# A change to a kernel

A Trainium2 kernel in raw Bass. Each change is traced through the code before it is run; then its result is given, and at the end why.

## The inputs

From the reference program:

~~~python
D_MODEL = 1024
BATCH = 1
SEQ = 256
DEPTH = 2
HEAD_DIM = 64
H_SB = 4
H_FOX = 4
H_MLA = 4
H_DIL = 4
N_HEADS_OUT = H_SB + H_FOX + H_MLA + H_DIL
D_MIX = N_HEADS_OUT * HEAD_DIM
Q_BLOCK = 128
ROPE_THETA = 10000.0
MLA_Q_LORA = 256
MLA_KV_LORA = 128
MLA_NOPE = 64
MLA_ROPE = 32
MLA_V = HEAD_DIM
DIL_BRANCHES = ((128, 1), (512, 4), (2048, 16))
N_BR = len(DIL_BRANCHES)
N_SB = 3 * H_SB * HEAD_DIM
N_FOX = 3 * H_FOX * HEAD_DIM + H_FOX
N_MLA = MLA_Q_LORA + MLA_KV_LORA + MLA_ROPE
N_DIL = 3 * N_BR * H_DIL * HEAD_DIM
N_IN = N_SB + N_FOX + N_MLA + N_DIL
N_GROUPS = 4
EXPERTS_PER_GROUP = 4
N_EXPERTS = N_GROUPS * EXPERTS_PER_GROUP
TOP_K = 2
D_EXPERT = 512
MOE_BLOCK = 256
LN_EPS = 1e-5
RMS_EPS = 1e-6
D_FF = ((8 * D_MODEL // 3 + 127) // 128) * 128
FFN_HALF = 0.5
N_SUB = 3
ML_HEADS = 4
ML_QK = D_MODEL // 2
ML_V = D_MODEL
ML_DK = ML_QK // ML_HEADS
ML_DV = ML_V // ML_HEADS
ML_CHUNK = 64
ML_IN = 2 * ML_QK + 2 * ML_V + 2 * ML_HEADS
MB_EXPAND = 2
MB_GROUPS = 4
def setup_inputs(seed=0):
    out = dict(first_inputs(seed))
    for name, value in second_inputs(seed + 1).items():
        if name != "x":
            out[name + "_2"] = value
    return out
def setup_inputs(seed=0):
    import zlib
    import numpy as np
    out = dict(_drawn_inputs(seed))
    spreads = {}
    factors = {'b_forget': 3.361,
     'g_cq': 7.152,
     'g_ckv': 5.346,
     'g_head': 4.293,
     'b_group': 8.0,
     'b_expert': 8.0,
     'mb_conv_b_2': 8.0,
     'mb_D_2': 3.714}
    for name, (base, spread) in spreads.items():
        noise = np.random.default_rng([zlib.crc32(name.encode()), seed]).standard_normal(out[name].shape)
        drawn = base * np.exp(spread * noise) if base else spread * noise
        out[name] = __import__('jax').numpy.asarray(drawn.astype(out[name].dtype))
    for name, factor in factors.items():
        out[name] = (out[name] * factor).astype(out[name].dtype)
    return out
~~~

## The kernel

This version passes the check below. Parts that the changes do not touch are left out, as marked.

~~~python
from contextlib import ExitStack, contextmanager
import numpy as np
import concourse.bass as bass
from concourse import mybir
F32 = mybir.dt.float32
F32R = mybir.dt.float32r
ALU = mybir.AluOpType
ACT = mybir.ActivationFunctionType
AX = mybir.AxisListType.X
P = 128
RAW = 3
SPLIT = 2
PIECE = 2048
NEG = -1e30
# ... lines 15 to 18 left out
    def at(self, more=0, times=1, per=1):
        value = times * ((self.count + more) // per)
        for i, n in self.around:
            value = i * (n * times // per) + value
        return value
    def add(self, n=1):
        self.count += n
# ... lines 26 to 29 left out
        self.raw, self.piece, self.proj = Tally(), Tally(), Tally()
        self.tr_act, self.tr_dve, self.turn, self.row = Tally(), Tally(), Tally(), Tally()
        self.y, self.mlp, self.head = Tally(), Tally(), Tally()
        self.group, self.gathered, self.block = Tally(), Tally(), Tally()
        self.even, self.odd, self.fixed, self.chunk = Tally(), Tally(), Tally(), Tally()
        self.ada, self.over, self.root = Tally(), Tally(), Tally()
        self.pe_step, self.act_step, self.dve_step = Tally(), Tally(), Tally()
# ... lines 37 to 42 left out
    def add(self, **more):
        for name, n in more.items():
            self.all[TALLIES.index(name)].add(n)
    @contextmanager
    def loop(self, engine, n, per):
        before = self.counts()
# ... lines 49 to 64 left out
        bias = np.where(valid, 0.0, NEG).astype(np.float32)
        return np.concatenate([bias[:P, :P], bias[P:, :]], axis=1)
    def column_layout(valid):
        bias = np.where(valid, 0.0, NEG).astype(np.float32).T
        return np.concatenate([bias[:P, :], bias[P:, P:]], axis=1)
    dist = q - k
    masks = [row_layout(dist >= 0)]
# ... lines 72 to 80 left out
    mid = np.where(k >= P, (q >= P) & (q <= k), 0) - np.where(k < P, (q > k) & (q < P), 0)
# ... lines 82 to 101 left out
def build(nc, A, out):
    S, D = A["x"].shape[1:]
    L = A["w_in"].shape[0]
    NT = S // P
    KD = D // P
    E, FE = A["w1"].shape[1], A["w1"].shape[3]
    DFF = A["ffn_w1_2"].shape[3]
    HD = 64
    ALPHA = (2.0 * L) ** 0.25
    N_IN = A["w_in"].shape[2]
    FOX, MLA, DIL = 768, 1540, 1956
    DQ, DKV, DR = 256, 128, 32
    ML_HEADS, ML_DK, ML_DV = 4, 128, 256
    MB_DI, MB_G, MB_H = 2048, 4, 32
# ... lines 116 to 118 left out
    with ctx:
        def sb(name, shape):
            return ctx.enter_context(nc.sbuf_tensor(name, shape, F32))
        def sem(name):
            return ctx.enter_context(nc.semaphore(name))
        def at(name, shape, dtype, where):
            return nc.alloc_sbuf_tensor_at(name, shape, dtype, offset=where)
# ... lines 126 to 136 left out
        proj_all, proj_at = region("proj", NT * N_IN)
        feat_all, feat_at = region("feat", 28 * S)
        wide, wide_at = region("wide", 4096)
        heads_all, heads_at = region("heads", 6 * 384)
        temp = sb("temp", [P, 3072])
        kv_all, kv_at = region("kv", NT * 512)
        kv = kv_all[:, :].rearrange("p (t n) -> p t n", t=NT)
        proj = proj_all[:, :].rearrange("p (t n) -> p t n", t=NT)
        feat = feat_all[:, :].rearrange("p (b s) -> p b s", s=S)
        heads = heads_all[:, :].rearrange("p (b n) -> p b n", n=384)
# ... lines 147 to 151 left out
        MTh = at("MTh", [P, 2 * KD, S], F32R, feat_at)
        MTl = at("MTl", [P, 2 * KD, S], F32R, proj_at)
# ... lines 154 to 161 left out
        masks_all = sb("masks", [P, 6 * 384])
        masks = masks_all[:, :].rearrange("p (a n) -> p a n", n=384)
# ... lines 164 to 181 left out
        mid_all = sb("mid", [P, NT * S])
        mid = mid_all[:, :].rearrange("p (t s) -> p t s", t=NT)
        c_wide = mid_all[:, 0:KD * 63].rearrange("p (k n) -> p k n", n=63)
        ident = sb("ident", [P, P])
        later = sb("later", [P, P])
        ones = sb("ones", [P, P])
        rank = sb("rank", [P, 16])
# ... lines 189 to 194 stand in the diff
        b_router = sb("b_router", [P, L, 20])
        wr_h = ctx.enter_context(nc.sbuf_tensor("wr_h", [P, L, KD, 20], F32R))
        wr_l = ctx.enter_context(nc.sbuf_tensor("wr_l", [P, L, KD, 20], F32R))
        g_cq = sb("g_cq", [P, L, 2])
        g_ckv = sb("g_ckv", [P, L])
        g_head = sb("g_head", [P, L, KD])
        b_gate = sb("b_gate", [P, 8])
        ml_norm = sb("ml_norm", [P, KD])
# ... lines 203 to 209 stand in the diff
        rs = sb("rs", [P, 3, 32])
        row_base = sb("row_base", [P, L, 4])
        part_weight = sb("part_weight", [96, 1])
        half = sb("half", [P, 8])
        y_row = ctx.enter_context(nc.sbuf_tensor("y_row", [P, 2, NT], mybir.dt.int32))
        small = sb("small", [P, 12, 64])
# ... lines 216 to 219 left out
        ps = ctx.enter_context(nc.psum_tensor("ps", [P, 8, 512], F32))
# ... lines 221 to 235 left out
        proj_act = sem("proj_moved_by_act")
        proj_dve = sem("proj_moved_by_dve")
# ... lines 238 to 250 left out
        pe_did = sem("pe_did")
        act_did = sem("act_did")
        dve_did = sem("dve_did")
# ... lines 254 to 260 left out
        output_used = sem("output_used")
        ada_added = sem("ada_added")
        mid_loaded = sem("mid_loaded")
# ... lines 264 to 272 stand in the diff
        state_used = sem("state_used")
        ones_set = sem("ones_set")
        pick_ready = sem("pick_ready")
# ... lines 276 to 291 left out
        mean_ready = sem("mean_ready")
# ... lines 293 to 310 left out
        over_y_moved = sem("over_y_moved")
        over_stored = sem("over_stored")
# ... lines 313 to 319 stand in the diff
        for f in range(E - 1):
            TAKEN += [(f + 1, 0), (f + 1, 1), (f, 2)]
# ... lines 322 to 338 left out
        def raw_arrived(eng, t, ahead):
            i = t.raw.count + ahead
            eng.wait_ge(raw_ready[i % RAW], t.raw.at(RAW + ahead, 16, RAW))
        def split_scalar(act, t, n=PIECE, raw_ahead=0):
            raw_arrived(act, t, t.ahead + raw_ahead)
            act.wait_ge(piece_done, t.piece.at(1 + t.ahead))
            i = (t.piece.count + t.ahead) % SPLIT
            j = (t.raw.count + t.ahead + raw_ahead) % RAW
            nc.scalar.copy(w_hi[:, i, 0:n], ring[:, j, 0:n]).then_inc(hi_ready, 1)
            t.ahead += 1
        def split_vector(dve, t, n=PIECE, raw_ahead=0):
            dve.wait_ge(hi_ready, t.piece.at(1 + t.ahead))
            i = (t.piece.count + t.ahead) % SPLIT
            j = (t.raw.count + t.ahead + raw_ahead) % RAW
            nc.vector.tensor_tensor(w_lo[:, i, 0:n], ring[:, j, 0:n], w_hi[:, i, 0:n].bitcast(F32),
                                    ALU.subtract).then_inc(raw_used, 1)
            t.ahead += 1
# ... lines 356 to 369 left out
        def products_ready(eng, t, more=1):
            eng.wait_ge(piece_done, t.piece.at(more + SPLIT))
        KH = KD // 2
        x_lhs = lambda b, tt: (XTh[:, b, tt * P:(tt + 1) * P], XTl[:, b, tt * P:(tt + 1) * P])
        def project_sync(sp, t, w, c0, widths):
            for n in widths:
                for k0 in range(0, w.shape[0], KH * P):
                    load_piece(sp, t, blocks_of(w[k0:k0 + KH * P, c0:c0 + n]))
                c0 += n
                t.add(proj=1)
        def project_tensor(pe, t, lhs, widths, depth=2, arrived=None, behind=None):
# ... lines 381 to 398 left out
        def project_first(eng, t, split, widths):
            for _ in range(2):
                split(eng, t, KH * widths[0])
        def project_move(eng, t, split, tt, widths, take, depth=2, behind=None):
# ... lines 403 to 419 left out
        def projected(eng, t):
            eng.wait_ge(proj_act, t.proj.at(1))
            eng.wait_ge(proj_dve, t.proj.at(1))
# ... lines 423 to 471 left out
        def transposed(eng, t):
            eng.wait_ge(tr_act, t.tr_act.at(1))
            eng.wait_ge(tr_dve, t.tr_dve.at(1))
        def pairs(src, dst, blocks, scale=None):
# ... lines 476 to 483 left out
        def turn_groups(src, high, low, blocks, scale=None):
# ... lines 485 to 498 left out
        def turn_tensor(pe, t, groups):
            for g, blocks in enumerate(groups):
                pe.wait_ge(turned_lo, t.turn.at(1))
                for c, src in blocks:
                    last = nc.tensor.transpose(ps[:, 4 + g % 2, c:c + P], src, ident[:, :])
                last.then_inc(turned, 1)
                t.add(turn=1)
            pe.wait_ge(turned_lo, t.turn.at(2))
# ... lines 507 to 550 left out
        def root_arrived(dve, t):
            dve.wait_ge(root_ready, t.root.at(1))
            t.add(root=1)
# ... lines 554 to 572 left out
        def softplus_scalar(act, t, n):
            act.wait_ge(dve_did, t.dve_step.at(1))
            nc.scalar.activation(small[:, 1, 0:n], small[:, 3, 0:n], ACT.Exp, scale=-1.0)
            act.drain()
            nc.scalar.activation(small[:, 2, 0:n], small[:, 1, 0:n], ACT.Ln, bias=1.0).then_inc(act_did, 1)
            t.add(dve_step=1, act_step=1)
# ... lines 579 to 616 left out
        def mlp_up_tensor(pe, t, n, arrived=None):
# ... lines 618 to 681 left out
        def y_vector(dve, t, h, weight, piece, behind_first=None):
# ... lines 683 to 696 left out
        ADA_IN_HEADS = 28
# ... lines 698 to 981 left out
            def turn(f):
                pe.wait_ge(moe_h_done, t.fixed.at(f + 1))
                for q in range(2):
                    last = nc.tensor.transpose(ps[:, 4, (f % 2) * 256 + q * P:(f % 2) * 256 + (q + 1) * P],
                                               moe_h[:, f % 2, :].rearrange("p (c q) -> p q c", q=2)[:, q, :],
                                               ident[:, :])
                last.then_inc(moe_turned, 1)
# ... lines 989 to 1070 left out
            def silu(f):
                act.wait_ge(up_done, t.fixed.at(f + 1))
                if f >= 2:
                    act.wait_ge(moe_h_done, t.fixed.at(f - 1))
                nc.scalar.activation(moe_silu[:, f % 2, :], ps[:, f % 2, 0:256], ACT.Silu).then_inc(moe_silu_done, 1)
# ... lines 1076 to 1110 left out
        def expert_vector(dve, t, l, first, second):
            TT, TS, STT = nc.vector.tensor_tensor, nc.vector.tensor_scalar, nc.vector.scalar_tensor_tensor
# ... lines 1113 to 1123 left out
            def move(g):
                n = 64 * N_OVER if GROUPS[g] == 2 else 512
                for i in range(4):
                    dve.wait_ge(gather_to_dve, t.gathered.at(4 * g + i + 1))
                    nc.vector.tensor_copy(XG[GROUPS[g]][:, 2 * i + 1, 0:n], ps[:, 3, 0:n]).then_inc(gather_dve, 1)
# ... lines 1129 to 1350 left out
        def pv_tensor(out_ps, pT, v):
            n = v(0).shape[-1]
            nc.tensor.matmul(out_ps[:, 0:n], pT[:, 0:P], v(0), start=True, stop=True)
            nc.tensor.matmul(out_ps[:, n:2 * n], pT[:, P:2 * P], v(0), start=True, stop=False)
            return nc.tensor.matmul(out_ps[:, n:2 * n], pT[:, 2 * P:3 * P], v(1), start=False, stop=True)
# ... lines 1356 to 1459 left out
            def output(i):
                pe.wait_ge(probsT_ready, t.head.at(i + 1))
                if i >= 1:
                    pe.wait_ge(output_used, t.head.at(i))
                pv_tensor(output_in, probsT(i), HEADS[i]["v"]).then_inc(output_ready, 1)
# ... lines 1465 to 1484 left out
            def move(i):
                act.wait_ge(probs_turned, t.head.at(i + 1))
                if i >= 2:
                    act.wait_ge(output_ready, t.head.at(i - 1))
                nc.scalar.copy(probsT(i), ps[:, 2 + i % 2, 0:384]).then_inc(probsT_ready, 1)
# ... lines 1490 to 1500 left out
                nc.vector.scalar_tensor_tensor(logits(i), ps[:, scores_bank(i), 0:384], HEADS[i]["scale"],
                                               masks[:, HEADS[i]["mask"], :], ALU.mult, ALU.add)
# ... lines 1503 to 1507 left out
            def use(i):
                dve.wait_ge(output_ready, t.head.at(i + 1))
                nc.vector.reciprocal(rden[:, i, :], den[:, i, :])
                dve.drain()
                nc.vector.tensor_tensor(HEADS[i]["out"], output_in.rearrange("p (t d) -> p t d", t=NT),
                                        rden[:, i, :].unsqueeze(2).to_broadcast([P, NT, HD]),
                                        ALU.mult).then_inc(output_used, 1)
# ... lines 1515 to 1523 left out
        OUT = [512, 512]
# ... lines 1525 to 1645 left out
        def route_vector(dve, t, l):
# ... lines 1647 to 1657 left out
            TT, TS = nc.vector.tensor_tensor, nc.vector.tensor_scalar
# ... lines 1659 to 1748 left out
        def over_vector(dve, t, l):
            TT, TS = nc.vector.tensor_tensor, nc.vector.tensor_scalar
# ... lines 1751 to 1810 left out
        flat = proj_all[:, :]
# ... lines 1812 to 1823 left out
        def scale_pool(pool, n):
            if n > 0:
                pool.wait_ge(y_new, 2 * n)
            for dst, r in ((scale1, 1), (shift, 0)):
                pool.dma_start(dst, mod_rows[n, r].partition_broadcast(P)).then_inc(scale_loaded, 16)
        def post_pool(pool, n):
            if n > 0:
                pool.wait_ge(x_new, 2 * n)
            pool.dma_start(post, mod_rows[n, 2].partition_broadcast(P)).then_inc(post_loaded, 16)
        def sublayers_pool(pool):
# ... lines 1834 to 1836 left out
            for n, (l, s) in enumerate(SECOND):
                for tt in range(NT):
                    norm_pool(pool, 4 * n + tt, 2 + tt)
                if n > 0:
# ... lines 1841 to 1847 stand in the diff
        def before_tensor(pe, t, n):
            projected(pe, t)
# ... lines 1850 to 1858 left out
        def x_arrived(pe, t, k, tt):
            pe.wait_ge(turned_lo, t.turn.at(2 - 3 + 2 * k + tt))
        def before_scalar(act, t, n):
# ... lines 1862 to 1870 left out
            for g in range(4):
                tt, b0 = g // 2, 4 * (g % 2)
                act.wait_ge(turned, t.turn.at(1))
# ... lines 1874 to 1876 left out
        def before_vector(dve, t, n, clear):
            STT, TT = nc.vector.scalar_tensor_tensor, nc.vector.tensor_tensor
# ... lines 1879 to 1885 left out
            for g in TURNED_ORDER:
# ... lines 1887 to 1890 left out
                dve.wait_ge(turned_hi, t.turn.at(1 + g))
# ... lines 1892 to 1923 left out
        def ffn_sync(sp, t, l, f):
            w1, w3, w2 = A["ffn_w1_2"][l, f], A["ffn_w3_2"][l, f], A["ffn_w2_2"][l, f]
# ... lines 1926 to 2019 left out
        def mlstm_vector(dve, t):
# ... lines 2021 to 2024 left out
            TT = nc.vector.tensor_tensor
# ... lines 2026 to 2042 left out
            for h in range(ML_HEADS):
                dve.wait_ge(pe_did, t.pe_step.at(1))
# ... lines 2045 to 2053 left out
                dve.wait_ge(act_did, t.act_step.at(1))
# ... lines 2055 to 2065 left out
                dve.wait_ge(pe_did, t.pe_step.at(3))
# ... lines 2067 to 2074 left out
            dve.wait_ge(act_did, t.act_step.at())
# ... lines 2076 to 2078 left out
            nc.vector.tensor_scalar(rs[:, 0, 0:8], small[:, 7, 0:8], 1.0 / ML_DV, 1e-6, ALU.mult,
                                    ALU.add).then_inc(mean_ready, 1)
            root_arrived(dve, t)
            w3 = wide[:, 0:2 * D].rearrange("p (n d) -> p n d", d=ML_DV)
            TT(w3, w3, rs[:, 2, 0:8].unsqueeze(2).to_broadcast([P, 8, ML_DV]), ALU.mult)
            dve.drain().then_inc(dve_did, 1)
            t.add(act_step=1, dve_step=2)
            TT(ml_out, ml_out, mlp_proj[:, :, 2 * ML_QK + ML_V:ML_GATE], ALU.mult)
            dve.drain().then_inc(dve_did, 1)
            turn_vector(dve, t, ml_blocks()[1])
# ... lines 2089 to 2318 stand in the diff
        def loads():
            a = A
            bcast = lambda v: v.partition_broadcast(P)
            out = [
                (masks[:, :, :], a["c_masks"]), (rope64[:, :, :], a["c_rope64"]), (rope32[:, :, :], a["c_rope32"]),
                (cum[:, :, :], a["c_cum"]), (part_weight[:, :], a["c_weight"]),
                (later[:, :], a["c_later"]), (rank[:, :], a["c_rank"]),
                (row_base[:, :, :], a["c_row"]),
                (b_forget[:, :, :], bcast(a["b_forget"])),
# ... lines 2328 to 2334 stand in the diff
                (ml_norm[:, :], a["ml_norm_w_2"][0].rearrange("(b p) -> p b", p=P)),
                (mb_norm[:, :], a["mb_norm_w_2"][0].rearrange("(b p) -> p b", p=P)),
                (conv_b[:, :], a["mb_conv_b_2"][0].rearrange("(b p) -> p b", p=P)),
            ]
            for j in range(4):
                out.append((conv_w[:, j, :], a["mb_conv_w_2"][0, j].rearrange("(b p) -> p b", p=P)))
# ... lines 2341 to 2369 left out
        def _(pool):
            nc.gpsimd.memset(rows[:, :, :], 0.0).then_inc(ones_set, 1)
            nc.gpsimd.memset(ones[:, :], 1.0).then_inc(ones_set, 1)
# ... lines 2373 to 2378 left out
            pool.wait_ge(loaded, 16 * N_LOADS)
            flat = lambda w: w[:, :, :, :].rearrange("p l k n -> p (l k n)")
# ... lines 2381 to 2463 left out
    A = {name: nc.dram_tensor(f"in_{name}", a.shape, F32, kind="ExternalInput").ap()
         for name, a in arrays.items()}
# ... lines 2466 to 2469 left out
~~~

## The check

Each version is built for the chip and then run in the instruction-level simulator with its race detector on. The run must end, and the outputs must be finite and agree with the reference within bounds. A version can fail by a data race, a semaphore race, a deadlock, NaN or inf, wrong values, a read of memory that it has not written, or a refusal by the build. The simulator fills memory that was never written with NaN and refuses most reads of bytes that still belong to an earlier tile. The race detector takes semaphore waits and drains, with what follows from them, as order. Queue order serves between TensorE's matmuls and transposes, except in the row-tile case below; on another engine it does not order a compute instruction's write after an earlier compute instruction's read, whatever the distance. It also counts as data races, when nothing orders them, two engines on one PSUM bank and 32-partition quadrant, reads included; two matmuls from different row tiles of one tiling mode into one bank and quadrant; and two Pool instructions in which different Q7 cores both read or both write the same 16 partitions, the cores being counted from each operand's start partition. A wait on an engine's compute instruction covers its earlier compute instructions. Most reads of SBUF or PSUM bytes last written under another tensor's name are refused, padding included.

## Change 1, to the kernel above

~~~diff
--- before.py
+++ after.py
@@ -189,6 +189,8 @@
         rows = sb("rows", [P, L, D])
         rowT_at = nc.sbuf_base
         rowT = sb("rowT", [32, 2, S])
+        decay_rows = at("decay_rows", [64, S], F32R, rowT_at)
+        pick_row = at("pick_row", [64, 32], F32R, rowT_at + 4 * S)
         route = at("route", [P, 456], F32, rowT_at)
         over_row = at("over_row", [P, 48 + 8], mybir.dt.int32, rowT_at + 4 * 456)
         b_forget = sb("b_forget", [P, L, 4])
@@ -203,7 +205,8 @@
         mb_norm = sb("mb_norm", [P, 16])
         conv_w = sb("conv_w", [P, 4, 24])
         conv_b = sb("conv_b", [P, 24])
-        mb_head = sb("mb_head", [P, 3, 32])
+        mb_head = sb("mb_head", [P, 2, 32])
+        D_skip = sb("D_skip", [P, 16])
         c_feat = sb("c_feat", [P, KD])
         stats = sb("stats", [P, NT, 2, 6])
         mv = sb("mv", [P, NT, 2])
@@ -264,9 +267,19 @@
         conv_read = sem("conv_read")
         conv_done = sem("conv_done")
         conv_turned = sem("conv_turned")
+        pair_used = [sem(f"pair_used{k}") for k in range(2)]
+        scored = sem("scored")
+        xs_turned = sem("xs_turned")
+        mid_read = sem("mid_read")
+        row_read = [sem(f"row_read{k}") for k in range(2)]
+        gated = sem("gated")
+        sq_ready = sem("sq_ready")
+        sq_used = sem("sq_used")
+        mt_normed = sem("mt_normed")
+        mt_high = sem("mt_high")
+        mt_ready = sem("mt_ready")
         conv_first = sem("conv_first")
         decay_row = sem("decay_row")
-        decay_ready = sem("decay_ready")
         decays = sem("decays")
         weights_ready = sem("weights_ready")
         state_out = sem("state_out")
@@ -313,7 +326,7 @@
         y_stored = [sem(f"y_stored{k}") for k in range(2)]
         y_back = [sem(f"y_back{k}") for k in range(NT)]
         done = {}
-        N_LOADS = 33
+        N_LOADS = 34
         N_OVER = 7
         N_BLOCKS = E + N_OVER
         TAKEN = [(0, 0), (0, 1)]
@@ -1841,7 +1854,7 @@
                     post_pool(pool, n)
                 if n + 1 < len(SECOND):
                     scale_pool(pool, n + 1)
-                if s == 1:
+                if s == 1 and l == 0:
                     root_pool(pool, 8)
                 for tt in range(NT):
                     norm_pool(pool, 4 * n + 2 + tt, tt)
@@ -2089,230 +2102,340 @@
             project_move(dve, t, split_vector, 1, OUT, lambda j, src: nc.vector.tensor_copy(Y[:, 1, j * 512:(j + 1) * 512], src))
             projected(dve, t)
         MB_CB = 24
-        XBC = 6
-        Z_W = [512] * 4 + [512] * XBC + [32]
-        mb_z = flat[:, 0:NT * MB_DI].rearrange("p (t n) -> p t n", t=NT)
-        xs = wide[:, :].rearrange("p (t n) -> p t n", t=NT)
+        MB_W = [512, 32, 512] + [512] * 8
+        DT, Z0 = 1, 7
+        N_TURNED = 10
+        chunk_of = [0, 2, 3, 4, 5, 6, 7, 8, 9, 10]
+        conv_block = lambda m: 16 + m if m < 8 else m - 8
+        zT = proj_all[:, 0:4096].rearrange("p (b s) -> p b s", s=S)
+        yT = feat[:, 0:16, :]
+        xdt = wide[:, :].rearrange("p (t n) -> p t n", t=NT)
         bc = temp[:, 0:4 * 384].rearrange("p (g n) -> p g n", n=384)
         conv_acc = temp[:, 0:2048].rearrange("p (a n) -> p a n", n=S)
-        xbc = heads_all[:, 0:2048].rearrange("p (a t n) -> p a t n", a=2, t=NT)
-        dt_tok, dtA, a_mid = (small[:, 8 + i, :] for i in range(3))
-        dt_bias, A_log, D_skip = (mb_head[:, i, :] for i in range(3))
+        gated_sq = temp[:, 2048:3072].rearrange("p (a n) -> p a n", n=S)
+        rootT = temp[:, 2048:3072]
+        normed = temp[:, 0:1024].rearrange("p (a n) -> p a n", n=S)
+        staged = heads_all[:, 0:2048].rearrange("p (a t n) -> p a t n", a=2, t=NT)
+        weight = lambda h: heads[:, h % 6, :]
+        dt_tok, a_mid = small[:, 8, :], small[:, 11, :]
+        dtA = small[:, 9:11, :]
+        dt_bias, A_log = (mb_head[:, i, :] for i in range(2))
         tok32 = lambda a: a.rearrange("p (t h) -> p t h", t=NT)
-        def xs_blocks():
-            reads, moves = [], []
-            for tt in range(NT):
-                for b in range(0, 16, 4):
-                    reads.append([(P, i * P, feat[:, b + i, tt * P:(tt + 1) * P]) for i in range(4)])
-                    moves.append([(xs[:, tt, b * P:(b + 4) * P], P, 0, 512, None)])
-            return reads, moves
-        def mb_blocks():
-            return turn_groups(lambda b, tt: xs[:, tt, b * P:(b + 1) * P], MTh, MTl, 16,
-                               lambda b: mb_norm[:, b:b + 1])
+        PAIRS = (["chunk0", "sums", "chunk1", "chunk2", "chunk3", "chunk4", "chunk5", "chunk6", "bc0", "bc1",
+                  "chunk7", "chunk8", "chunk9"] + [f"xs{q}" for q in range(4)])
+        pair_at = lambda name: 4 + 2 * (PAIRS.index(name) % 2)
+        def pair_free(pe, name):
+            v = PAIRS.index(name)
+            if v >= 2:
+                pe.wait_ge(pair_used[v % 2], v // 2)
+        def pair_done(instruction, name):
+            instruction.then_inc(pair_used[PAIRS.index(name) % 2], 1)
+        def turned_block(u, i):
+            return ps[:, pair_at(f"chunk{u}") + i // 2, (i % 2) * S:(i % 2 + 1) * S]
         def mamba_sync(sp, t):
-            project_sync(sp, t, A["mb_w_in_2"][0], 0, Z_W)
+            w = A["mb_w_in_2"][0]
+            for c0, widths in ((2 * MB_DI, [512]), (2 * MB_DI + 1024, [32]), (2 * MB_DI + 512, [512]),
+                               (MB_DI, [512] * 4), (0, [512] * 4)):
+                project_sync(sp, t, w, c0, widths)
             project_sync(sp, t, A["mb_w_out_2"][0], 0, OUT)
-        def xbc_source(c, i):
-            return ps[:, 4 + 2 * (c % 2) + i // 2, (i % 2) * S:(i % 2 + 1) * S]
         def mamba_tensor(pe, t):
-            def turn(j):
-                c = j - 5
-                if c < 0:
-                    return
-                pe.wait_ge(proj_act, t.proj.at())
-                pe.wait_ge(proj_dve, t.proj.at())
-                if c >= 2:
-                    pe.wait_ge(conv_read, 4 * (c - 1))
+            def turn(u):
+                name = f"chunk{u}"
+                pe.wait_ge(proj_act, t.proj.at(1 if u == N_TURNED - 1 else 0))
+                pe.wait_ge(proj_dve, t.proj.at(1 if u == N_TURNED - 1 else 0))
+                pair_free(pe, name)
                 for i in range(4):
                     for tt in range(NT):
-                        last = nc.tensor.transpose(xbc_source(c, i)[:, tt * P:(tt + 1) * P],
-                                                   xbc[:, c % 2, tt, i * P:(i + 1) * P], ident[:, :])
+                        last = nc.tensor.transpose(turned_block(u, i)[:, tt * P:(tt + 1) * P],
+                                                   staged[:, u % 2, tt, i * P:(i + 1) * P], ident[:, :])
                 last.then_inc(conv_turned, 1)
-            project_tensor(pe, t, x_lhs, Z_W, arrived=x_arrived, behind=turn)
+            def sums():
+                pe.wait_ge(dve_did, t.dve_step.at(2))
+                pe.wait_ge(mid_loaded, 16)
+                pair_free(pe, "sums")
+                b, dA = pair_at("sums"), dtA
+                for tt in range(NT):
+                    for st in range(NT):
+                        nc.tensor.matmul(ps[:, b, 32 * tt:32 * tt + 32], mid[:, st, tt * P:(tt + 1) * P],
+                                         dA[:, st, 0:32], start=(st == 0), stop=(st == NT - 1))
+                for st in range(NT):
+                    last = nc.tensor.matmul(ps[0:64, b + 1, 0:S], dA[:, st, :],
+                                            mid[:, st, :], start=(st == 0), stop=(st == NT - 1))
+                last.then_inc(pe_did, 1)
+            def scores():
+                pe.wait_ge(conv_done, 8)
+                for k in range(2):
+                    pair_free(pe, f"bc{k}")
+                    for i in range(2):
+                        g, b = 2 * k + i, pair_at(f"bc{k}") + i
+                        Bg, Cg = feat[:, 16 + g, :], feat[:, 20 + g, :]
+                        nc.tensor.matmul(ps[:, b, 0:S], Bg[:, 0:P], Cg, start=True, stop=True)
+                        last = nc.tensor.matmul(ps[:, b, S:384], Bg[:, P:S], Cg[:, P:S], start=True, stop=True)
+                    last.then_inc(scored, 1)
+            def behind(j):
+                if j == DT:
+                    turn(0)
+                elif j == DT + 1:
+                    sums()
+                elif j > DT + 1:
+                    turn(j - 2)
+                if j == Z0 + 1:
+                    scores()
+            project_tensor(pe, t, x_lhs, MB_W, arrived=x_arrived, behind=behind)
+            turn(N_TURNED - 1)
             pe.wait_ge(conv_done, MB_CB)
-            transpose_tensor(pe, t, xs_blocks()[0])
-            transposed(pe, t)
-            projected(pe, t)
-            for g in range(MB_G):
-                Bg, Cg = feat[:, 16 + g, :], feat[:, 20 + g, :]
-                nc.tensor.matmul(ps[:, g, 0:S], Bg[:, 0:P], Cg, start=True, stop=True)
-                last = nc.tensor.matmul(ps[:, g, S:384], Bg[:, P:S], Cg[:, P:S], start=True, stop=True)
-            last.then_inc(pe_did, 1)
-            pe.wait_ge(dve_did, t.dve_step.at(3))
-            pe.wait_ge(mid_loaded, 16)
-            dA = tok32(dtA)
-            for tt in range(NT):
-                for st in range(NT):
-                    nc.tensor.matmul(ps[:, 6, 32 * tt:32 * tt + 32], mid[:, st, tt * P:(tt + 1) * P],
-                                     dA[:, st, :], start=(st == 0), stop=(st == NT - 1))
-            for st in range(NT):
-                last = nc.tensor.matmul(ps[0:32, 7, 0:S], dA[:, st, :], mid[:, st, :],
-                                        start=(st == 0), stop=(st == NT - 1))
-            last.then_inc(pe_did, 1)
-            pe.wait_ge(dve_did, t.dve_step.at(4))
-            t.add(pe_step=2, act_step=2, dve_step=4)
+            for q in range(4):
+                name = f"xs{q}"
+                pair_free(pe, name)
+                for tt in range(NT):
+                    for i in range(4):
+                        last = nc.tensor.transpose(ps[:, pair_at(name) + tt, i * P:(i + 1) * P],
+                                                   feat[:, 4 * q + i, tt * P:(tt + 1) * P], ident[:, :])
+                last.then_inc(xs_turned, 1)
             def row(h):
-                if h >= 4:
-                    pe.wait_ge(decay_ready, h - 3)
-                nc.tensor.matmul(ps[:, h % 4, 0:S], ident[0:32, h:h + 1].to_broadcast([32, P]),
-                                 rowT[0:32, 0, :], start=True, stop=True).then_inc(decay_row, 1)
-            def output(h):
-                pe.wait_ge(weights_ready, h + 1)
                 if h >= 2:
-                    pe.wait_ge(state_used, h - 1)
-                pv_tensor(ps[:, 6 + h % 2, 0:2 * HD], heads[:, 4 + h % 2, :],
-                          lambda tt: xs[:, tt, h * HD:(h + 1) * HD]).then_inc(state_out, 1)
-            for h in range(3):
-                row(h)
-            for h in range(MB_H):
-                if h + 3 < MB_H:
-                    row(h + 3)
-                output(h)
-            t.add(act_step=2, dve_step=3, root=1)
-            pe.wait_ge(dve_did, t.dve_step.at())
-            turn_tensor(pe, t, mb_blocks()[0])
+                    pe.wait_ge(row_read[h % 2], h // 2)
+                nc.tensor.matmul(ps[:, h % 2, 0:S], pick_row[:, h:h + 1].to_broadcast([64, P]),
+                                 decay_rows[:, :], start=True, stop=True).then_inc(decay_row, 1)
+            def output(p):
+                pe.wait_ge(weights_ready, 2 * p + 2)
+                if p >= 4:
+                    pe.wait_ge(state_used, p - 3)
+                for st, c0 in ((0, 0), (1, P)):
+                    for i in range(2):
+                        h = 2 * p + i
+                        last = nc.tensor.matmul(ps[64 * i:64 * i + 64, 4 + p % 4, c0:S], xdt[:, st, h * HD:(h + 1) * HD],
+                                                weight(h)[:, st * S:st * S + S - c0], start=(st == 0), stop=(st == 1))
+                last.then_inc(state_out, 1)
+            def square_sum(p):
+                pe.wait_ge(sq_ready, p + 1)
+                g = p // 4
+                nc.tensor.matmul(ps[:, 3 - g // 2, (g % 2) * S:(g % 2 + 1) * S], ones[:, :], gated_sq[:, p % 4, :],
+                                 start=(p % 4 == 0), stop=(p % 4 == 3)).then_inc(sq_used, 1)
+            row(0)
+            row(1)
+            pe.wait_ge(pair_used[0], (len(PAIRS) + 1) // 2)
+            pe.wait_ge(pair_used[1], len(PAIRS) // 2)
+            for p in range(16):
+                if p < 15:
+                    row(2 * p + 2)
+                    row(2 * p + 3)
+                output(p)
+                if p >= 2:
+                    square_sum(p - 2)
+            square_sum(14)
+            square_sum(15)
+            t.add(pe_step=1, act_step=3, dve_step=3)
+            def mt_arrived(pe, t, k, tt):
+                pe.wait_ge(mt_ready, 4 * (k + 1))
             m_lhs = lambda b, tt: (MTh[:, b, tt * P:(tt + 1) * P], MTl[:, b, tt * P:(tt + 1) * P])
-            project_tensor(pe, t, m_lhs, OUT, depth=4)
+            project_tensor(pe, t, m_lhs, OUT, depth=4, arrived=mt_arrived)
         def mamba_take(eng, tt):
             move = nc.scalar.copy if tt == 0 else nc.vector.tensor_copy
             def take(j, src):
-                c = j - 4
-                if c < 0:
-                    return move(mb_z[:, tt, j * 512:(j + 1) * 512], src)
-                if c == XBC:
+                if j == DT:
                     return move(tok32(dt_tok)[:, tt, :], src)
-                if c >= 2:
-                    eng.wait_ge(conv_turned, c - 1)
-                return move(xbc[:, c % 2, tt, :], src)
+                u = chunk_of.index(j)
+                if u >= 2:
+                    eng.wait_ge(conv_turned, u - 1)
+                return move(staged[:, u % 2, tt, :], src)
             return take
         def mamba_scalar(act, t):
-            def silu(c):
-                for b in range(4 * c, 4 * c + 4):
-                    act.wait_ge(conv_read, b + 1)
-                    nc.scalar.activation(feat[:, b, :], conv_acc[:, b % 8, :], ACT.Silu,
+            def silu(u):
+                for m in range(4 * u, 4 * u + 4):
+                    b = conv_block(m)
+                    act.wait_ge(conv_read, m + 1)
+                    nc.scalar.activation(feat[:, b, :], conv_acc[:, m % 8, :], ACT.Silu,
                                          bias=conv_b[:, b:b + 1]).then_inc(conv_done, 1)
-            def first_tap(j):
-                c = j - 5
-                if c < 0:
-                    return
-                act.wait_ge(conv_turned, c + 1)
-                if c >= 2:
-                    act.wait_ge(conv_done, 4 * (c - 1))
-                for i in range(4):
-                    b = 4 * c + i
-                    nc.scalar.activation(conv_acc[:, b % 8, :], xbc_source(c, i), ACT.Copy,
+            def first_tap(u):
+                act.wait_ge(conv_turned, u + 1)
+                if u >= 2:
+                    act.wait_ge(conv_done, 4 * (u - 1))
+                for m in range(4 * u, 4 * u + 4):
+                    b = conv_block(m)
+                    nc.scalar.activation(conv_acc[:, m % 8, :], turned_block(u, m % 4), ACT.Copy,
                                          scale=conv_w[:, 3, b:b + 1]).then_inc(conv_first, 1)
-                if c > 0:
-                    silu(c - 1)
-            project_move(act, t, split_scalar, 0, Z_W, mamba_take(act, 0), behind=first_tap)
-            silu(XBC - 1)
-            projected(act, t)
-            nc.scalar.activation(mb_z, mb_z, ACT.Silu)
-            project_first(act, t, split_scalar, OUT)
-            transposed_move_scalar(act, t, xs_blocks()[1])
-            softplus_scalar(act, t, 64)
+                if u > 0:
+                    silu(u - 1)
+            def gate(u):
+                act.wait_ge(conv_turned, u + 1)
+                b, name = 4 * (u - 6), f"chunk{u}"
+                for k in range(2):
+                    last = nc.scalar.activation(zT[:, b + 2 * k:b + 2 * k + 2, :].rearrange("p b s -> p (b s)"),
+                                                ps[:, pair_at(name) + k, :], ACT.Silu)
+                pair_done(last, name)
+            def behind(j):
+                if j == DT:
+                    softplus_scalar(act, t, 64)
+                    act.drain()
+                    nc.scalar.activation(A_log, A_log, ACT.Exp).then_inc(act_did, 1)
+                    t.add(act_step=1)
+                elif DT < j <= Z0:
+                    first_tap(j - 2)
+                elif j == Z0 + 1:
+                    silu(5)
+                if j > Z0:
+                    gate(j - 2)
+            project_move(act, t, split_scalar, 0, MB_W, mamba_take(act, 0), behind=behind)
+            gate(N_TURNED - 1)
+            act.wait_ge(mid_read, 1)
+            def bound(h):
+                act.wait_ge(decay_row, h + 1)
+                if h >= 6:
+                    act.wait_ge(state_out, h // 2 - 2)
+                for st, (c0, c1) in enumerate(((0, S), (S, 384))):
+                    last = nc.scalar.activation(weight(h)[:, c0:c1], ps[:, 1, st * P:S], ACT.Relu, scale=-1.0,
+                                                bias=tok32(a_mid)[:, st, h:h + 1])
+                last.then_inc(row_read[1], 1)
+            def exponential(h):
+                act.wait_ge(row_read[h % 2], h // 2 + 1)
+                nc.scalar.activation(weight(h), weight(h), ACT.Exp, scale=(1.0, -1.0)[h % 2]).then_inc(decays, 1)
+            def squares(p):
+                act.wait_ge(gated, p + 1)
+                if p >= 4:
+                    act.wait_ge(sq_used, p - 3)
+                nc.scalar.activation(gated_sq[:, p % 4, :], yT[:, p, :], ACT.Square).then_inc(sq_ready, 1)
+            bound(1)
+            exponential(0)
+            exponential(1)
+            for p in range(16):
+                if p < 15:
+                    bound(2 * p + 3)
+                    exponential(2 * p + 2)
+                    exponential(2 * p + 3)
+                if p >= 1:
+                    squares(p - 1)
+                if p in (4, 8):
+                    split_scalar(act, t)
+            squares(15)
+            t.add(pe_step=1, dve_step=2)
+            act.wait_ge(dve_did, t.dve_step.at())
+            nc.scalar.activation(rootT, rootT, ACT.Ln)
             act.drain()
-            nc.scalar.activation(A_log, A_log, ACT.Exp).then_inc(act_did, 1)
-            t.add(pe_step=2, act_step=1, dve_step=3)
-            for h in range(MB_H):
-                act.wait_ge(decay_ready, h + 1)
-                if h >= 2:
-                    act.wait_ge(weights_ready, h - 1)
-                nc.scalar.activation(heads[:, 2 + h % 2, :], heads[:, h % 2, :], ACT.Exp).then_inc(decays, 1)
-            act.wait_ge(dve_did, t.dve_step.at(1))
-            for i in range(NT):
-                for g in range(4):
-                    last = nc.scalar.activation(temp[:, 0:512], xs[:, i, g * 512:(g + 1) * 512], ACT.Square,
-                                                accum_out=small[:, 7, 4 * i + g:4 * i + g + 1])
-                    act.drain()
-            act.drain().then_inc(act_did, 1)
-            t.add(act_step=2, dve_step=3, root=1)
-            act.drain().then_inc(act_did, 1)
-            turn_scalar(act, t, mb_blocks()[1])
+            nc.scalar.activation(rootT, rootT, ACT.Exp, scale=-0.5).then_inc(act_did, 1)
+            t.add(act_step=1)
+            for b in range(16):
+                act.wait_ge(mt_normed, b + 1)
+                nc.scalar.copy(MTh[:, b, :], normed[:, b % 4, :]).then_inc(mt_high, 1)
             project_move(act, t, split_scalar, 0, OUT,
                          lambda j, src: nc.scalar.copy(Y[:, 0, j * 512:(j + 1) * 512], src), depth=4)
         def mamba_vector(dve, t):
-            TT, STT = nc.vector.tensor_tensor, nc.vector.scalar_tensor_tensor
-            def conv(j):
-                c = j - 5
-                if c < 0:
-                    return
-                dve.wait_ge(conv_turned, c + 1)
-                for i in range(4):
-                    b = 4 * c + i
-                    src, acc = xbc_source(c, i), conv_acc[:, b % 8, :]
-                    if i % 2 == 0:
-                        dve.wait_ge(conv_first, b + 2)
+            TT, TS, STT = nc.vector.tensor_tensor, nc.vector.tensor_scalar, nc.vector.scalar_tensor_tensor
+            def conv(u):
+                dve.wait_ge(conv_turned, u + 1)
+                for m in range(4 * u, 4 * u + 4):
+                    b = conv_block(m)
+                    src, acc = turned_block(u, m % 4), conv_acc[:, m % 8, :]
+                    if m % 2 == 0:
+                        dve.wait_ge(conv_first, m + 2)
                     for d in (1, 2, 3):
                         if d > 1:
                             dve.drain()
                         last = STT(acc[:, d:S], src[:, 0:S - d], conv_w[:, 3 - d, b:b + 1], acc[:, d:S],
                                    ALU.mult, ALU.add)
                     last.then_inc(conv_read, 1)
-            project_move(dve, t, split_vector, 1, Z_W, mamba_take(dve, 1), behind=conv)
-            projected(dve, t)
-            project_first(dve, t, split_vector, OUT)
-            transposed_move_vector(dve, t, xs_blocks()[1])
-            TT(tok32(small[:, 0, :]), tok32(dt_tok), dt_bias.unsqueeze(1).to_broadcast([P, NT, 32]), ALU.add)
-            dve.drain()
-            softplus_vector(dve, t, 64)
-            t.add(act_step=1)
+                dve.drain()
+                pair_done(dve.drain(), f"chunk{u}")
+            def step_sizes():
+                dve.wait_ge(proj_act, t.proj.at(1))
+                dve.drain()
+                TT(tok32(small[:, 0, :]), tok32(dt_tok), dt_bias.unsqueeze(1).to_broadcast([P, NT, 32]), ALU.add)
+                dve.drain()
+                softplus_vector(dve, t, 64)
+                t.add(act_step=1)
+                dve.wait_ge(act_did, t.act_step.at())
+                nc.vector.tensor_copy(dt_tok, small[:, 5, :])
+                for k in range(2):
+                    last = STT(dtA[:, :, 32 * k:32 * k + 32], tok32(small[:, 5, :]), -1.0,
+                               A_log.unsqueeze(1).to_broadcast([P, NT, 32]), ALU.mult, ALU.mult)
+                last.then_inc(dve_did, 1)
+                t.add(dve_step=1)
+            def sums():
+                b = pair_at("sums")
+                dve.wait_ge(pe_did, t.pe_step.at(1))
+                t.add(pe_step=1)
+                nc.vector.tensor_copy(a_mid, ps[:, b, 0:64]).then_inc(mid_read, 1)
+                nc.vector.tensor_copy(decay_rows[:, :], ps[0:64, b + 1, 0:S])
+                TT(pick_row[:, :], ident[0:64, 0:32], ident[0:64, 32:64], ALU.add)
+                dve.drain()
+                pair_done(TT(decay_rows[32:64, :], ps[32:64, b + 1, 0:S], decay_rows[32:64, :].bitcast(F32),
+                             ALU.subtract), "sums")
+            def scores():
+                dve.wait_ge(conv_done, MB_CB)
+                for k in range(2):
+                    dve.wait_ge(scored, k + 1)
+                    for i in range(2):
+                        last = STT(bc[:, 2 * k + i, :], masks[:, 5, :], -1.0, ps[:, pair_at(f"bc{k}") + i, 0:384],
+                                   ALU.is_ge, ALU.mult)
+                    pair_done(last, f"bc{k}")
+            def behind(j):
+                if j == DT:
+                    step_sizes()
+                elif j == DT + 1:
+                    conv(0)
+                    sums()
+                elif DT + 1 < j <= Z0:
+                    conv(j - 2)
+                elif j == Z0 + 1:
+                    scores()
+            project_move(dve, t, split_vector, 1, MB_W, mamba_take(dve, 1), behind=behind)
+            for q in range(4):
+                dve.wait_ge(xs_turned, q + 1)
+                for tt in range(NT):
+                    last = TT(xdt[:, tt, 512 * q:512 * (q + 1)].rearrange("p (h d) -> p h d", d=HD),
+                              ps[:, pair_at(f"xs{q}") + tt, :].rearrange("p (h d) -> p h d", d=HD),
+                              tok32(dt_tok)[:, tt, 8 * q:8 * q + 8].unsqueeze(2).to_broadcast([P, 8, HD]), ALU.mult)
+                pair_done(last, f"xs{q}")
+            def bound(h):
+                dve.wait_ge(decay_row, h + 1)
+                if h >= 6:
+                    dve.wait_ge(state_out, h // 2 - 2)
+                for st, (c0, c1) in enumerate(((0, S), (S, 384))):
+                    last = TS(weight(h)[:, c0:c1], ps[:, 0, st * P:S], tok32(a_mid)[:, st, h:h + 1], 0.0,
+                              ALU.subtract, ALU.min)
+                last.then_inc(row_read[0], 1)
+            def weigh(h):
+                dve.wait_ge(decays, h + 1)
+                TT(weight(h), weight(h), bc[:, h // (MB_H // MB_G), :], ALU.mult).then_inc(weights_ready, 1)
+            def skip(p):
+                dve.wait_ge(state_out, p + 1)
+                STT(yT[:, p, :], yT[:, p, :], D_skip[:, p:p + 1], ps[:, 4 + p % 4, 0:S], ALU.mult,
+                    ALU.add).then_inc(state_used, 1)
+            def gate(p):
+                dve.wait_ge(state_used, p + 1)
+                TT(yT[:, p, :], yT[:, p, :], zT[:, p, :], ALU.mult).then_inc(gated, 1)
+            dve.wait_ge(mid_read, 1)
+            bound(0)
+            for p in range(16):
+                if p < 15:
+                    bound(2 * p + 2)
+                weigh(2 * p)
+                if p >= 1:
+                    skip(p - 1)
+                weigh(2 * p + 1)
+                if p >= 1:
+                    gate(p - 1)
+                if p in (4, 8):
+                    split_vector(dve, t)
+            skip(15)
+            gate(15)
+            dve.wait_ge(sq_used, 16)
+            for k in range(2):
+                last = TS(rootT[:, 512 * k:512 * (k + 1)], ps[:, 3 - k, :], 1.0 / 512, 1e-6, ALU.mult, ALU.add)
+            last.then_inc(dve_did, 1)
+            t.add(dve_step=1, act_step=1)
             dve.wait_ge(act_did, t.act_step.at())
-            nc.vector.tensor_copy(dt_tok, small[:, 5, :])
-            STT(tok32(dtA), tok32(small[:, 5, :]), -1.0, A_log.unsqueeze(1).to_broadcast([P, NT, 32]),
-                ALU.mult, ALU.mult).then_inc(dve_did, 1)
-            dve.wait_ge(pe_did, t.pe_step.at(1))
-            nc.vector.tensor_copy(bc, ps[:, 0:4, 0:384])
-            dve.drain().then_inc(dve_did, 1)
-            dve.wait_ge(pe_did, t.pe_step.at(2))
-            nc.vector.tensor_copy(a_mid, ps[:, 6, 0:64])
-            nc.vector.tensor_copy(rowT[0:32, 0, :], ps[0:32, 7, 0:S])
-            dve.drain().then_inc(dve_did, 1)
-            t.add(pe_step=2, dve_step=3)
-            am, dts = tok32(a_mid), tok32(dt_tok)
-            def exponent(h):
-                dve.wait_ge(decay_row, h + 1)
-                if h >= 2:
-                    dve.wait_ge(decays, h - 1)
-                for st, (c0, c1) in enumerate(((0, S), (S, 384))):
-                    last = STT(heads[:, h % 2, c0:c1], ps[:, h % 4, st * P:S], am[:, st, h:h + 1],
-                               masks[:, 5, c0:c1], ALU.subtract, ALU.add)
-                last.then_inc(decay_ready, 1)
-            def weights(h):
-                dve.wait_ge(decays, h + 1)
-                if h >= 2:
-                    dve.wait_ge(state_out, h - 1)
-                for st, (c0, c1) in enumerate(((0, S), (S, 384))):
-                    last = STT(heads[:, 4 + h % 2, c0:c1], heads[:, 2 + h % 2, c0:c1], dts[:, st, h:h + 1],
-                               bc[:, h // (MB_H // MB_G), c0:c1], ALU.mult, ALU.mult)
-                last.then_inc(weights_ready, 1)
-            def use(h):
-                dve.wait_ge(state_out, h + 1)
-                x = xs[:, :, h * HD:(h + 1) * HD]
-                STT(x, x, D_skip[:, h:h + 1], ps[:, 6 + h % 2, 0:2 * HD].rearrange("p (t d) -> p t d", t=NT),
-                    ALU.mult, ALU.add).then_inc(state_used, 1)
-            exponent(0)
-            for h in range(MB_H):
-                if h + 1 < MB_H:
-                    exponent(h + 1)
-                weights(h)
-                if h >= 1:
-                    use(h - 1)
-            use(MB_H - 1)
-            dve.drain()
-            TT(xs, xs, mb_z, ALU.mult)
-            dve.drain().then_inc(dve_did, 1)
-            t.add(act_step=1, dve_step=1)
-            dve.wait_ge(act_did, t.act_step.at())
-            nc.vector.tensor_scalar(rs[:, 0, 0:8], small[:, 7, 0:8], 1.0 / 512, 1e-6, ALU.mult,
-                                    ALU.add).then_inc(mean_ready, 1)
-            root_arrived(dve, t)
-            w3 = wide[:, :].rearrange("p (n d) -> p n d", d=512)
-            TT(w3, w3, rs[:, 2, 0:8].unsqueeze(2).to_broadcast([P, 8, 512]), ALU.mult)
-            dve.drain().then_inc(dve_did, 1)
-            dve.drain().then_inc(dve_did, 1)
-            t.add(act_step=1, dve_step=2)
-            turn_vector(dve, t, mb_blocks()[1])
+            def normalise(b):
+                if b >= 4:
+                    dve.wait_ge(mt_ready, b - 3)
+                STT(normed[:, b % 4, :], yT[:, b, :], mb_norm[:, b:b + 1], rootT[:, (b // 4) * S:(b // 4 + 1) * S],
+                    ALU.mult, ALU.mult).then_inc(mt_normed, 1)
+            normalise(0)
+            for b in range(16):
+                if b < 15:
+                    normalise(b + 1)
+                dve.wait_ge(mt_high, b + 1)
+                TT(MTl[:, b, :], normed[:, b % 4, :], MTh[:, b, :].bitcast(F32), ALU.subtract).then_inc(mt_ready, 1)
             project_move(dve, t, split_vector, 1, OUT,
                          lambda j, src: nc.vector.tensor_copy(Y[:, 1, j * 512:(j + 1) * 512], src), depth=4)
             projected(dve, t)
@@ -2328,7 +2451,8 @@
                 (b_router[:, :, 0:4], bcast(a["b_group"])), (b_router[:, :, 4:20], bcast(a["b_expert"])),
                 (b_gate[:, :], bcast(a["ml_b_gate_2"][0])),
                 (mb_head[:, 0, :], bcast(a["mb_dt_bias_2"][0])), (mb_head[:, 1, :], bcast(a["mb_A_log_2"][0])),
-                (mb_head[:, 2, :], bcast(a["mb_D_2"][0])),
+                (D_skip[0:64, :], a["mb_D_2"][0].rearrange("(p i) -> i p", i=2)[0].partition_broadcast(64)),
+                (D_skip[64:128, :], a["mb_D_2"][0].rearrange("(p i) -> i p", i=2)[1].partition_broadcast(64)),
                 (g_cq[:, :, :], a["g_cq"].rearrange("l (b p) -> p l b", p=P)),
                 (g_ckv[:, :], a["g_ckv"].rearrange("l p -> p l")),
                 (g_head[:, :, :], a["g_head"].rearrange("l (b h) d -> (h d) l b", h=2)),
~~~

### Trace

1. Hunks in order.
 - SBUF: `decay_rows` [64,256] F32R at `rowT_at`; `pick_row` [64,32] at +1024 bytes.
 - `mb_head` shrinks to 2 rows and `D_skip` [P,16] is added.
 - Thirteen semaphores come, `decay_ready` goes; `N_LOADS` becomes 34.
 - `root_pool(pool, 8)` only for l == 0.
 - Mamba is rewritten: projection order, PSUM pairs 4/5 and 6/7, feature-major output, squares in banks 2/3, direct MTh/MTl.
 - `mb_D_2` is loaded by two DMAs.

2. Space and loads. `rowT` is 2·256·4 = 2048 bytes per partition; `decay_rows` ends at 1024, `pick_row` at 1152. `mb_head` loses 128 bytes and `D_skip` costs 64. One load became two, so 34 matches. `D_skip[0:64]` takes heads 2p and the upper half 2p+1, as yT block p holds them.

3. Projection order. Columns: B 4096, dt 5120, C 4608, x 2048.., z 0... `MB_W` has 11 widths in that order. `conv_block` sends m<8 to feat 16..23 and the rest to 0..15.
 - The old code turned projection j-1 in behind(j) under `t.proj.at()` and waited `at(1)` after the loop. The new `turn(j-2)` maps j=3 to chunk 1, projection 2; j=10 to chunk 8, projection 9; `turn(9)` uses `at(1)`. The meaning agrees.
 - `step_sizes` waits `proj_act` at(1) inside DVE's behind(1). Whether `project_move` advances `proj` before calling `behind` is in left-out lines.

4. Pairs. PE order is chunk0, sums, chunk1..6, bc0, bc1, chunk7..9, xs0..3, the order of `PAIRS` (17 names). User v waits `pair_used[v%2] >= v//2`.
 - chunk1 (v=2) needs 1, from chunk0. chunk6 (v=7) needs 3: sums, chunk2, chunk4. bc1 (v=9) needs 4, including chunk6 from ACT's `gate(6)`.
 - Could PE in behind(8) and ACT block each other? `gate(6)` follows `silu(5)`, which needs conv(5) on DVE in its behind(7), which needs PE turn(5), already issued. No cycle.
 - The final waits 9 and 8 cover all 17. Each release precedes the next same-parity user, so counts are unambiguous.

5. ACT and DVE on one bank. Blocks m, m+1 share a bank; DVE waits `conv_first >= m+2` at even m, so both ACT taps there are over. Release comes from DVE after its last read. Gate chunks have ACT as sole reader.

6. Step counts. dve_did: softplus 1, dtA 2, rootT 3. PE waits at(2) for dtA and adds 3. ACT adds 1+2 before its wait, 3 in all. act_did: softplus, A_log, rootT; each side totals 3. pe_did 1 everywhere.
 - `root` is removed from PE, ACT and DVE together with Pool's call. `root_pool`'s own counting is left out.

7. Sums. `dtA` is [P,2,64] with two equal halves, so `ps[0:64, 7, 0:S]` has rows 32..63 equal to 0..31. `decay_rows` keeps the high part, then after a drain rows 32..63 become the residual. `pick_row` has ones at r and r+32, so the K=64 product gives high plus low.
 - Who orders row(0) after these writes? `pair_done` on the last TT, which chunk2 (v=3) awaits on PE. Both tensors are fully written under their own names.

8. Banks for rows. Before row(0), `turn(9)` waited for all projection moves, so banks 0..3 are drained. Even rows use bank 0, read by DVE; odd rows bank 1, read by ACT. row(2) waits row_read[0]>=1, row(31) waits row_read[1]>=15.

9. Weights. Slots are h%6. bound(6) waits state_out>=1, which frees heads 0 and 1; bound(31) waits 13, freeing head 25. `staged` shares `heads_all`, but decay_row 1 follows the PE turns.
 - Values: DVE has min(row−a,0), ACT relu(a−row), then exp scaled 1 or −1; both agree. Acausal entries stay at most 1 and `bc` makes them zero through `is_ge`.
 - `bc` lies over `conv_acc`; scores waits conv_done 24, when every silu has read it. `bc` to `weigh` is ordered through row_read[0] and decays.

10. Loop, deadlock question. p=0: DVE bound(2) needs row(2), issued before output(0); weigh(0) needs exponential(0). p=1: ACT squares(0) needs gate(0), behind weigh(3), whose exponential(3) was issued at p=0. p=4: ACT split follows squares(3); DVE's split follows gate(3). p=15: no bounds remain; squares(15) follows gate(15). No circle. Each split uses n=2048 = 4·512, two in all, replacing `project_first`.

11. Output matmuls. M=64 at partitions 0 and 64, K=128. The two starts in bank 4+p%4 touch different quadrant pairs. The PSUM page of the Trainium skill makes clearing per bank and quadrant, so the second start does not erase the first half. st=1 accumulates into columns 128..255. From p=4 the bank waits state_used>=p-3.

12. Squares. Four products per group; g=1 opens in bank 3 after g=0 has closed, and clearing bits leaves its data. squares(4) waits sq_used 1. rootT overwrites `gated_sq` after sq_used 16; bank 3−k matches group order. The drain between Ln and Exp covers their RAW.

13. Aliases. MTh[b] overwrites yT[b] after mt_normed b+1; ACT's own earlier read of yT is ordered by sq_ready, sq_used, dve_did. MTl overwrites zT, whose DVE reads are covered through gated to sq_used. normed reuse waits mt_ready b−3. `mt_arrived` asks 4(k+1), matching four blocks a piece; k=3 asks 16. Banks 2/3 are read before mt_ready moves.

14. xdt. Written to `wide` after xs_turned, hence after the last projection product. yT is overwritten only after state_out, later on PE than the transposes. dt_tok is separated by conv's drains. Other users of `temp[:, 2048:3072]` are left out.

15. Weighing. No printed line yields a fault. The riskiest new access is the F32R read of `decay_rows` in row(0), closed by `pair_done(TT(decay_rows[32:64, :]...), "sums")` with chunk2's `pair_free`. Residual doubt sits in hidden `project_move` order, Pool's root counting and the semaphore total. The forecast is a pass.

Verdict before the run: it passes the check (chance of passing: 77 in 100).

### Result

The version passed the check. It also gave the right result on a Trainium2 chip.

## Why change 1 passed

A near version produced NaN or inf:

~~~text
NonfiniteError: dt.float32@ps_set+512:[[4096, 128], [1, 256]]_acted has 3450 nonfinite elements, 10.528564453125%
~~~

From that version to this one (the hunks that bear on the fault; 8 others are left out):

~~~diff
--- before.py
+++ after.py
@@ -2277,12 +2280,15 @@
             gate(N_TURNED - 1)
             act.wait_ge(mid_read, 1)
-            def exponentials(h):
+            def bound(h):
                 act.wait_ge(decay_row, h + 1)
-                if h >= 2:
-                    act.wait_ge(weights_ready, h - 1)
+                if h >= 6:
+                    act.wait_ge(state_out, h // 2 - 2)
                 for st, (c0, c1) in enumerate(((0, S), (S, 384))):
-                    last = nc.scalar.activation(decay(h)[:, c0:c1], ps[:, h % 2, st * P:S], ACT.Exp,
-                                                bias=tok32(minus_mid)[:, st, h:h + 1])
-                last.then_inc(decays, 1)
+                    last = nc.scalar.activation(weight(h)[:, c0:c1], ps[:, 1, st * P:S], ACT.Relu, scale=-1.0,
+                                                bias=tok32(a_mid)[:, st, h:h + 1])
+                last.then_inc(row_read[1], 1)
+            def exponential(h):
+                act.wait_ge(row_read[h % 2], h // 2 + 1)
+                nc.scalar.activation(weight(h), weight(h), ACT.Exp, scale=(1.0, -1.0)[h % 2]).then_inc(decays, 1)
             def squares(p):
                 act.wait_ge(gated, p + 1)
@@ -2373,24 +2387,37 @@
                               tok32(dt_tok)[:, tt, 8 * q:8 * q + 8].unsqueeze(2).to_broadcast([P, 8, HD]), ALU.mult)
                 pair_done(last, f"xs{q}")
-            def weights(h):
+            def bound(h):
+                dve.wait_ge(decay_row, h + 1)
+                if h >= 6:
+                    dve.wait_ge(state_out, h // 2 - 2)
+                for st, (c0, c1) in enumerate(((0, S), (S, 384))):
+                    last = TS(weight(h)[:, c0:c1], ps[:, 0, st * P:S], tok32(a_mid)[:, st, h:h + 1], 0.0,
+                              ALU.subtract, ALU.min)
+                last.then_inc(row_read[0], 1)
+            def weigh(h):
                 dve.wait_ge(decays, h + 1)
-                if h >= 4:
-                    dve.wait_ge(state_out, h // 2 - 1)
-                STT(weight(h), decay(h), 1.0, bc[:, h // (MB_H // MB_G), :], ALU.min,
-                    ALU.mult).then_inc(weights_ready, 1)
-            def use(p):
+                TT(weight(h), weight(h), bc[:, h // (MB_H // MB_G), :], ALU.mult).then_inc(weights_ready, 1)
+            def skip(p):
                 dve.wait_ge(state_out, p + 1)
                 STT(yT[:, p, :], yT[:, p, :], D_skip[:, p:p + 1], ps[:, 4 + p % 4, 0:S], ALU.mult,
                     ALU.add).then_inc(state_used, 1)
-                dve.drain()
+            def gate(p):
+                dve.wait_ge(state_used, p + 1)
                 TT(yT[:, p, :], yT[:, p, :], zT[:, p, :], ALU.mult).then_inc(gated, 1)
+            dve.wait_ge(mid_read, 1)
+            bound(0)
             for p in range(16):
-                weights(2 * p)
-                weights(2 * p + 1)
+                if p < 15:
+                    bound(2 * p + 2)
+                weigh(2 * p)
                 if p >= 1:
-                    use(p - 1)
+                    skip(p - 1)
+                weigh(2 * p + 1)
+                if p >= 1:
+                    gate(p - 1)
                 if p in (4, 8):
                     split_vector(dve, t)
-            use(15)
+            skip(15)
+            gate(15)
             dve.wait_ge(sq_used, 16)
             for k in range(2):
~~~

The easiest place to break is the exponential over the decay blocks (256 query columns for the first 128 keys, 128 for the rest), which still hold acausal entries. Step sizes are positive and `A_log` has been exponentiated, so `dtA` is negative. For entries where the query precedes the key, row minus midpoint sum is therefore positive and can be large.

The near version put `ps[:, h % 2, st * P:S]` straight into `ACT.Exp` with the `minus_mid` bias, and limited the result only afterwards with `ALU.min` on the Vector engine. By then the exponential had overflowed.

The message fits. An offset of 512 fp32 values is bank 1, and 256 columns is the `st` = 0 read of an odd head. 3450 of 128·256 = 32768 is 10.5286 per cent, and `_acted` likely names the ScalarE result.

The passing version bounds the argument first. Even heads use `ALU.subtract, ALU.min` with 0.0. Odd heads use `ACT.Relu, scale=-1.0` with bias `a_mid`, then `ACT.Exp` at scale -1.0. Every exponent is at most 0, so every decay is at most 1, and `is_ge` in `bc` then removes the acausal entries.

The deciding rule is the check's ban on non-finite values, shown by the message: a later minimum does not excuse an intermediate inf.

The trace in hindsight. The forecast was right. Step 9 decided it: "Acausal entries stay at most 1" is what both bounds give, though step 15 ranked `decay_rows` as the riskiest access and never named overflow. Recounted: 13 semaphores, 17 pair users with final waits 9 and 8, `bound(31)` waiting for 13, and three increments each of `act_did` and `dve_did`. The result settles the doubts left open in steps 3, 6 and 15 about `project_move`, Pool's root counting and the semaphore total. Those rested on left-out lines, as did the softplus increments on the Vector side in step 6.

To carry over. When a change drops an additive mask before an exponential and zeroes the unwanted entries afterwards, check that the exponent is bounded before the exponential, because a clamp after it leaves an inf on the way.
